# A change to a kernel

A Trainium2 kernel in raw Bass for eight cores. Each change is traced through the code before it is run; then its result is given, and at the end why.

## The inputs

From the reference program:

~~~python
D_MODEL = 1024
BATCH = 16
SEQ = 2048
DEPTH = 1
HEAD_DIM = 64
HEADS_PER_GROUP = 4
DILATION_GROUPS = ((128, 1), (512, 4), (2048, 16))
N_ATT_GROUPS = len(DILATION_GROUPS)
N_ATT_HEADS = N_ATT_GROUPS * HEADS_PER_GROUP
ATT_WIDTH = N_ATT_HEADS * HEAD_DIM
ATT_OUT_WIDTH = HEADS_PER_GROUP * HEAD_DIM
BLOCK = 128
POOL_WINDOWS = (2, 4, 8, 16)
N_POOL_GROUPS = len(POOL_WINDOWS)
POOL_WIDTH = D_MODEL
POOL_GROUP_WIDTH = POOL_WIDTH // N_POOL_GROUPS
IN_WIDTH = 3 * ATT_WIDTH + POOL_WIDTH + 2 * D_MODEL
D_FF = -(-8 * D_MODEL // (3 * 256)) * 256
N_ADA = 6
DEEPNORM_ALPHA = (2.0 * DEPTH) ** 0.25
DEEPNORM_BETA = (8.0 * DEPTH) ** -0.25
LN_EPS = 1e-5
kernel_name = "hybrid_dilated_attn_pool_deepnorm_adaln"
def setup_inputs(seed: int = 0) -> dict:
    key = jax.random.key(seed)
    ks = jax.random.split(key, 20)
    f32 = jnp.float32
    nrm = lambda k, shape, s: jax.random.normal(k, shape, f32) * s
    w_in = nrm(ks[3], (DEPTH, D_MODEL, IN_WIDTH), D_MODEL ** -0.5)
    w_in = w_in.at[:, :, 2 * ATT_WIDTH:3 * ATT_WIDTH].multiply(DEEPNORM_BETA)
    return {
        "x": nrm(ks[0], (BATCH, SEQ, D_MODEL), 1.0),
        "c": nrm(ks[1], (BATCH, D_MODEL), 1.0),
        "w_ada": nrm(ks[2], (DEPTH, D_MODEL, N_ADA * D_MODEL), 0.5 * D_MODEL ** -0.5),
        "b_ada": nrm(ks[4], (DEPTH, N_ADA * D_MODEL), 0.02),
        "w_in": w_in,
        "w_branch_att": nrm(ks[5], (DEPTH, ATT_OUT_WIDTH, D_MODEL), ATT_OUT_WIDTH ** -0.5),
        "w_pool_group": nrm(ks[6], (DEPTH, N_POOL_GROUPS, POOL_GROUP_WIDTH, POOL_GROUP_WIDTH), POOL_GROUP_WIDTH ** -0.5),
        "pool_scale": 1.0 + nrm(ks[7], (DEPTH, POOL_WIDTH), 0.1),
        "w_branch_pool": nrm(ks[8], (DEPTH, POOL_WIDTH, D_MODEL), POOL_WIDTH ** -0.5),
        "w_out": nrm(ks[9], (DEPTH, D_MODEL, D_MODEL), DEEPNORM_BETA * D_MODEL ** -0.5),
        "ln1_g": 1.0 + nrm(ks[10], (DEPTH, D_MODEL), 0.02),
        "ln1_b": nrm(ks[11], (DEPTH, D_MODEL), 0.02),
        "w_gate": nrm(ks[12], (DEPTH, D_MODEL, D_FF), D_MODEL ** -0.5),
        "w_up": nrm(ks[13], (DEPTH, D_MODEL, D_FF), D_MODEL ** -0.5),
        "w_down": nrm(ks[14], (DEPTH, D_FF, D_MODEL), DEEPNORM_BETA * D_FF ** -0.5),
        "ln2_g": 1.0 + nrm(ks[15], (DEPTH, D_MODEL), 0.02),
        "ln2_b": nrm(ks[16], (DEPTH, D_MODEL), 0.02),
    }
~~~

## The kernel

This version passes the check below. Parts that the changes do not touch are left out, as marked.

~~~python
import contextlib
import math
import numpy as np
import concourse.bass as bass
import concourse.mybir as mybir
from concourse.ap import AP
from concourse.bass_utils import run_bass_kernel_spmd
F32 = mybir.dt.float32
BF16 = mybir.dt.bfloat16
ALU = mybir.AluOpType
AF = mybir.ActivationFunctionType
P = 128
D = 1024
KC = 8
S = 2048
HALF = 1024
# ... lines 17 to 25 left out
NW = 6
# ... lines 27 to 38 left out
def const_tables():
# ... lines 40 to 44 left out
    bias = np.empty((128, 12, 256), np.float32)
# ... lines 46 to 67 left out
class Reg:
    __slots__ = ("w", "r")
    def __init__(self):
        self.w = None
        self.r = {}
# ... lines 73 to 78 left out
class Arena:
# ... lines 80 to 85 left out
    def R(self, off, n):
        return self.regs[off // self.gran:(off + n - 1) // self.gran + 1]
    def A(self, off, dims, p0=0, np_=P):
        return AP(self.tensor, p0 * self.pitch + off, [[self.pitch, np_]] + [list(d) for d in dims])
class K:
# ... lines 91 to 94 left out
        self.act = Eng(nc.scalar, self.sem("tl_act"))
        self.dve = Eng(nc.vector, self.sem("tl_dve"))
# ... lines 97 to 100 left out
    def sem(self, name):
        return self.es.enter_context(self.nc.semaphore(name))
    def sb(self, name, shape, dt):
        return self.es.enter_context(self.nc.sbuf_tensor(name, shape, dt))
# ... lines 105 to 131 left out
    def op(self, e, fn, reads=(), writes=()):
        if self.dry:
            return
        self._waits(e, reads, writes)
        e.tl.cnt += 1
        fn().then_inc(e.tl.sem, 1)
        self._record(e.tl, e.tl.cnt, reads, writes)
    def group(self, fns, reads=(), writes=(), inc=True):
        if self.dry:
            return
        e = self.pe
        self._waits(e, reads, writes)
        for fn in fns:
            ins = fn()
        tick = e.tl.cnt + 1
        if inc:
            ins.then_inc(e.tl.sem, 1)
            e.tl.cnt = tick
        self._record(e.tl, tick, reads, writes)
    def dma(self, q, tl, xfers, reads=(), writes=()):
# ... lines 152 to 164 left out
def build_program():
# ... lines 166 to 191 left out
    with contextlib.ExitStack() as es:
        k = K(nc, es)
        PE, ACT, DVE, POOL, SP = k.pe, k.act, k.dve, k.pool, k.sp
        bias_t = k.sb("bias_t", [P, 12, 256], F32)
        bands_t = k.sb("bands_t", [P, 12, 128], BF16)
        corr_t = k.sb("corr_t", [P, 4, 16], F32)
        onesm = k.sb("onesm", [P, P], BF16)
        ones_t = k.sb("ones_t", [P, 64], BF16)
        cT_t = k.sb("cT_t", [P, KC, NB], F32)
        scT_t = k.sb("scT_t", [P, KC, NB], BF16)
        badaT_t = k.sb("badaT_t", [P, 48], F32)
        modT = k.sb("modT", [P, 48, NB], F32)
        prm = k.sb("prm", [P, 5, KC], F32)
        A1 = k.sb("A1", [P, KC, NB], F32)
        A2 = k.sb("A2", [P, KC, NB], F32)
        G2 = k.sb("G2", [P, KC, NB], F32)
        B2 = k.sb("B2", [P, KC, NB], F32)
        GA = k.sb("GA", [P, 2, KC, NB], F32)
        eps_t = k.sb("eps_t", [P, 1], F32)
        watt = k.sb("watt", [P, 2, D], BF16)
        hT = k.sb("hT", [P, KC, S], BF16)
        attT = k.sb("attT", [P, 2, S], BF16)
        wring = k.sb("wring", [P, NW, KC * 256], BF16)
        T1 = k.sb("T1", [P, 8192], F32)
        T2 = k.sb("T2", [P, 8192], BF16)
# ... lines 217 to 222 stand in the diff
        st_t = k.sb("st_t", [P, 5, 512], F32)
        psum = [es.enter_context(nc.psum_tensor(f"ps{i}", [P, 512], F32)) for i in range(8)]
        ps_reg = [Reg() for _ in range(8)]
        ps_held = [False] * 8
        ps_next = [0]
        def new_bank(hold=False):
            for _ in range(16):
                i = ps_next[0]
                ps_next[0] = (i + 1) % 8
                if not ps_held[i]:
                    ps_held[i] = hold
                    return i
            raise RuntimeError("no psum bank")
        def ps_ap(bk, off, dims):
            b_ = psum[bk][:]
            return AP(b_.tensor, b_.offset + off, [[512, P]] + [list(d) for d in dims])
        aT1 = Arena(T1, 8192, 512)
        aT2 = Arena(T2, 8192, 512)
# ... lines 241 to 246 stand in the diff
        T3f_pitch = T3f.ap[0][0]
        sgp = sg_t[:].ap[0][0]
        def t4b(off, dims):
            return AP(T4b.tensor, T4b.offset + off, [[T4b_pitch, P]] + [list(d) for d in dims])
        def actT_ap(fl, off, n):
            return t4b(fl * 1024 + off, [[1, n]])
        def actT_regs(fl, off, n=512):
            return aT4.R((fl * 1024 + off) // 2, n // 2)
        def sg_ap(off, n, p0=0, np_=P):
            return AP(sg_t[:].tensor, sg_t[:].offset + p0 * sgp + off, [[sgp, np_], [1, n]])
        r_hT = [[Reg() for _ in range(4)] for _ in range(KC)]
        r_attT = [[Reg() for _ in range(4)] for _ in range(2)]
        r_w = [Reg() for _ in range(NW)]
        r_const = Reg()
        r_c0 = Reg()
        r_sc = Reg()
        r_mp = [Reg() for _ in range(4)]
        r_ones = Reg()
        r_xg = Reg()
        r_m2 = Reg()
        r_sg = [Reg() for _ in range(4)]
        r_t12 = [Reg() for _ in range(4)]
        r_ybs = [Reg() for _ in range(6)]
        r_st = [Reg() for _ in range(5)]
        r_watt = Reg()
        r_bands = Reg()
# ... lines 273 to 285 left out
        def pump():
            if k.dry:
                return
            while ring["free"] and ring["emitted"] < len(plan):
                j = ring["emitted"]
                s = ring["free"].pop(0)
                fn, rds = plan[j]
# ... lines 293 to 297 left out
        def wload(fn, rds=()):
# ... lines 299 to 312 left out
        def wv(slot, kk, c0, n):
            if slot >= NW:
                return hT[:, slot - NW, kk * 256 + c0: kk * 256 + c0 + n]
            return wring[:, slot, kk * 256 + c0: kk * 256 + c0 + n]
# ... lines 317 to 320 left out
        def mm_group(bank, cols, pairs, reads, inc=True):
            n = len(pairs)
            fns = [lambda lhsT=lhsT, rhs=rhs, i=i: nc.tensor.matmul(
# ... lines 324 to 326 left out
        def run(units, bg=None, per=1):
            for u in units:
                u()
                for _ in range(per):
                    if bg:
                        bg.pop(0)()
# ... lines 333 to 351 left out
        def mod_unit(it):
            rm = r_mp[it % 4] if it < 8 else r_m2
            sl = wload(wfull(w_ada[it]), [r_xg] if it == 8 else ())
            bk = new_bank()
            fns = []
# ... lines 357 to 363 left out
            j0 = 2 * it
# ... lines 365 to 380 left out
        def s0_first():
# ... lines 382 to 389 left out
            def load(tt, after):
                rds = [] if k.dry else [ring["landed"][after]]
                src = xT[0].rearrange("(k p) t -> p k t", p=P)[:, :, tt * 512:(tt + 1) * 512]
# ... lines 393 to 401 left out
            def mod(tt, m):
                src, regs = stage(tt, m)
# ... lines 404 to 447 left out
        def qk_units(ph, eng=None):
# ... lines 449 to 451 left out
            units = []
            for tt in range(4):
                for mc in range(2):
                    def u(mc=mc, tt=tt):
                        if mc == 0 and tt == 0:
                            st["s"] = wload(wfull(w_qk[ph]), [r_xg] if ph == 1 else ())
                        sl = st["s"]
                        bk = new_bank()
                        mm_group(bk, (0, 512), [(wv(sl, kk, mc * 128, 128), hT[:, kk, tt * 512:(tt + 1) * 512]) for kk in range(KC)],
                                 reads=[r_w[sl]] + [r_hT[kk][tt] for kk in range(KC)])
                        o = base + mc * 2048
                        if g == 0:
                            src, dst = psum[bk][:, :], aT2.A(o + 512 * tt, [[1, 512]])
                            regs = aT2.R(o + 512 * tt, 512)
                        elif g == 1:
                            src, dst = ps_ap(bk, 0, [[1, 4], [4, 128]]), aT2.A(o + 128 * tt, [[512, 4], [1, 128]])
                            regs = aT2.R(o, 2048)
                        else:
                            src, dst = ps_ap(bk, 0, [[1, 16], [16, 32]]), aT2.A(o + 32 * tt, [[128, 16], [1, 32]])
                            regs = aT2.R(o, 2048)
                        copy_evac(eng or k.evac_eng(), dst, src, 0.125 if mc == 0 else None, [ps_reg[bk]], regs)
                        if mc == 1 and tt == 3:
                            wfree(sl)
                    units.append(u)
            return units
        def v_units(g, eng=None):
            st = {}
            units = []
            for pr in range(8):
                def u(pr=pr):
                    if pr == 0:
                        st["s"] = wload(wfull(w_v[g]))
                    sv = st["s"]
                    gb = 2 * pr
                    bk = new_bank()
                    for j in range(2):
                        ts = tok_slice(g, gb + j)
                        tts = sorted(set([ts.start // 512, (ts.stop - 1) // 512])) if g == 0 else range(4)
                        mm_group(bk, (j * 256, j * 256 + 256), [(hT[:, kk, ts], wv(sv, kk, 0, 256)) for kk in range(KC)],
                                 reads=[r_w[sv]] + [r_hT[kk][t_] for kk in range(KC) for t_ in tts], inc=(j == 1))
                    copy_evac(eng or k.evac_eng(), aT3.A(gb * 256, [[1, 512]]), psum[bk][:, :], None, [ps_reg[bk]], aT3.R(gb * 256, 512))
                    if pr == 7:
                        wfree(sv)
                units.append(u)
            return units
        def pt_ap(sidx, rel, dims):
            if sidx < 8:
                return aT3.A(4096 + sidx * 512 + rel, dims)
            return t4b(4096 + (sidx - 8) * 512 + rel, dims)
        def pt_regs(sidx):
            if sidx < 8:
                return aT3.R(4096 + sidx * 512, 512)
            return aT4.R(2048 + (sidx - 8) * 256, 256)
        def att_parts(ph):
# ... lines 506 to 509 left out
            qkr = aT2.R(qo, 4096)
            def scores(pr):
                gb2 = 2 * pr
                ws = [256 if ((gb2 + j) % nb) < nb - 1 else 128 for j in range(2)]
                sbk = [new_bank(), new_bank()]
                fns = []
                for j in range(2):
                    gb = gb2 + j
                    for e_ in range(2):
                        kT = aT2.A(ko + gb * 128, [[1, 128]], p0=64 * e_, np_=64)
                        qT = aT2.A(qo + gb * 128, [[1, ws[j]]], p0=64 * e_, np_=64)
# ... lines 521 to 544 stand in the diff
                fns, rds = [], [r_ones]
                def acc(e_, col, lh, rh, first, final):
                    fns.append(lambda: nc.tensor.matmul(psum[ob][64 * e_:64 * e_ + 64, col:col + 128], lh, rh, start=first, stop=final))
                for j in range(2):
                    gb = gb2 + j
                    keys = [(gb, pr, j * 256)]
                    if gb % nb > 0:
                        keys.insert(0, (gb - 1, pr - 1, 384) if j == 0 else (gb - 1, pr, 128))
                    for (kb, kp, rel) in keys:
                        rds += aT3.R(kb * 256, 256) + pt_regs(kp % NPT) + pt_regs(NPT + kp % NPT)
                    for den in range(2):
                        for i, (kb, kp, rel) in enumerate(keys):
                            for e_ in range(2):
                                lh = ones_t[:] if den else aT3.A(kb * 256 + (2 * hp + e_) * 64, [[1, 64]])
                                acc(e_, den * 256 + j * 128, lh, pt_ap(NPT * e_ + kp % NPT, rel, [[1, 128]]), i == 0, i == len(keys) - 1)
                k.group(fns, reads=rds, writes=[ps_reg[ob]])
                src = ps_ap(ob, 0, [[256, 2], [1, 256]])
                o = 2 * hp * 2048
                if g == 0:
                    dst = aT1.A(o + 128 * gb2, [[2048, 2], [1, 256]])
                    aregs = aT1.R(o + 128 * gb2, 256) + aT1.R(o + 2048 + 128 * gb2, 256)
                    copy_evac(ACT if pr % 2 == 0 else DVE, dst, src, None, [ps_reg[ob]], aregs)
                    return
                if g == 1:
                    t0 = 512 * (gb2 % 4) + gb2 // 4
                    dst = aT1.A(o + t0, [[2048, 2], [4, 256]])
                    aregs = aT1.R(o + t0, 1024) + aT1.R(o + 2048 + t0, 1024)
                else:
                    src = ps_ap(ob, 0, [[256, 2], [128, 2], [1, 128]])
# ... lines 574 to 590 left out
        def att_all(fills):
            parts = [att_parts(ph) for ph in range(6)]
            vnext = {ph: v_units(ph // 2 + 1, ACT) for ph in (1, 3)}
            for t in range(26):
                fill = list(fills[t])
# ... lines 596 to 606 left out
                    ph, sp = divmod(t, 4)
                    for pr in (2 * sp, 2 * sp + 1):
                        post += parts[ph][0](pr)
                n = max(len(fill), 1)
                for i in range(max(n, len(post))):
                    if i < len(post):
                        post[i]()
                    if i < len(fill):
                        fill[i]()
        def p1_proj_units(pg_, hf):
# ... lines 617 to 623 stand in the diff
                def u(gi=gi, grp=grp):
                    if gi == 0:
                        st["s"] = wload(wfull(w_pi[pg_]))
                    sp_ = st["s"]
                    bk = new_bank()
                    for j, tau in enumerate(grp):
                        tk0 = t0 + 128 * (tau - 1)
                        mm_group(bk, (j * 256, j * 256 + 256),
                                 [(hT[:, kk, tk0:tk0 + 128], wv(sp_, kk, 0, 256)) for kk in range(KC)],
# ... lines 633 to 638 stand in the diff
            return units
        def p1_band_units(pg_, hf):
            wpool = POOL_W[pg_]
            ui = pg_ % 2
            units = []
            for cc in range(2):
                for tq in range(2):
                    def u(cc=cc, tq=tq):
                        pc = 2 * pg_ + cc
# ... lines 648 to 655 stand in the diff
                            opening = hf == 0 and tau == 1
# ... lines 657 to 663 stand in the diff
                            k.op(DVE, lambda: nc.vector.tensor_tensor(
                                aT2.A(pc * 1024, [[1, 16]]), psum[bk][:, 0:16], corr_t[:, pg_, :], ALU.mult),
                                reads=[ps_reg[bk], r_const], writes=regs)
                    units.append(u)
            return units
        def p1_units(hf):
            pr_ = [p1_proj_units(g, hf) for g in range(4)]
            bd = [p1_band_units(g, hf) for g in range(4)]
            return pr_[0] + pr_[1] + bd[0] + pr_[2] + bd[1] + pr_[3] + bd[2] + bd[3]
        def fold_units():
            ybp = ybs_t[:].ap[0][0]
            def wpg_ap(ec, g, c0):
                return AP(ybs_t[:].tensor, ybs_t[:].offset + ec * 1024 + g * 256 + c0, [[ybp, P], [1, 128]])
            def fetch():
                k.dma(SP, tl_pg, [(sg_ap(0, 2048), w_pgT.rearrange("p a g c -> p (a g c)"))], writes=r_sg)
            def prep():
                for ec in range(2):
                    for g in range(4):
                        o = ec * 1024 + g * 256
                        k.op(DVE, lambda o=o, g=g, ec=ec: nc.vector.tensor_scalar(
                            AP(ybs_t[:].tensor, ybs_t[:].offset + o, [[ybp, P], [1, 256]]), sg_ap(o, 256),
                            prm[:, 4, 2 * g + ec:2 * g + ec + 1], None, ALU.mult),
                            reads=r_sg + [r_const], writes=r_ybs)
            units = [fetch, prep]
            st = {}
            for m2 in range(4):
                for q in range(4):
                    def u(m2=m2, q=q):
                        if q == 0:
                            st["s"] = wload(wfull(w_bp[m2]))
                        sl = st["s"]
                        bk = new_bank()
                        for j in range(2):
                            kk = 2 * q + j
                            g, cc = kk // 2, kk % 2
                            mm_group(bk, (j * 256, j * 256 + 256),
                                     [(wpg_ap(ec, g, cc * 128), wv(sl, 2 * g + ec, 0, 256)) for ec in range(2)],
                                     reads=[r_w[sl]] + r_ybs, inc=(j == 1))
                        stg = u_t[:, m2 % 2, 0:8, :]
                        copy_evac(ACT, stg[:, 2 * q:2 * q + 2, :], psum[bk][:, :].rearrange("p (a c) -> p a c", c=256), None,
                                  [ps_reg[bk]], [aU[m2 % 2]])
                        if q == 3:
                            wfree(sl)
                            k.dma(SP, tl_f[m2 % 2], [(wfold[m2], stg)], reads=[aU[m2 % 2]], writes=[r_fold[m2]])
# ... lines 708 to 710 left out
        stat = {}
        def stats_feed(key, m, c0, w):
            yoff = m * 1024 + c0
            yreg = aT1.R(yoff, w)
            ysrc = aT1.A(yoff, [[1, w]])
            i0 = 2 * (feed["n"] % 3)
            feed["n"] += 1
            k.op(ACT, lambda: nc.scalar.copy(ybs_t[:, i0, 0:w], ysrc), reads=yreg, writes=[r_ybs[i0]])
            k.op(ACT, lambda: nc.scalar.activation(ybs_t[:, i0 + 1, 0:w], ysrc, AF.Square), reads=yreg, writes=[r_ybs[i0 + 1]])
            feed["q"].append((key, m, i0, w))
            while len(feed["q"]) > 2:
                stats_pe()
        def stats_pe():
            key, m, i0, w = feed["q"].pop(0)
            if m == 0:
                stat[key] = (new_bank(hold=True), new_bank(hold=True))
            for j in range(2):
                bk = stat[key][j]
                k.group([lambda bk=bk, j=j: nc.tensor.matmul(psum[bk][:, 0:w], onesm[:], ybs_t[:, i0 + j, 0:w], start=(m == 0), stop=(m == KC - 1))],
                        reads=[r_ybs[i0 + j], r_ones], writes=[ps_reg[bk]])
        def stats_flush():
            while feed["q"]:
                stats_pe()
        def ln_moments(key, si, w=512):
            bm, bq = stat[key]
            s1 = 2 + 2 * si
            k.op(ACT, lambda: nc.scalar.copy(st_t[:, s1, 0:w], psum[bm][:, 0:w]), reads=[ps_reg[bm]], writes=[r_st[s1]])
            k.op(ACT, lambda: nc.scalar.activation(st_t[:, 0, 0:w], psum[bm][:, 0:w], AF.Square), reads=[ps_reg[bm]], writes=[r_st[0]])
        def ln_rstd(key, si, w=512):
            bm, bq = stat[key]
            s0 = 1 + 2 * si
            k.op(DVE, lambda: nc.vector.tensor_tensor(st_t[:, 0, 0:w], psum[bq][:, 0:w], st_t[:, 0, 0:w], ALU.subtract),
                 reads=[ps_reg[bq], r_st[0]], writes=[r_st[0]])
            k.op(ACT, lambda: nc.scalar.activation(st_t[:, 0, 0:w], st_t[:, 0, 0:w], AF.Ln, bias=eps_t[:, 0:1]),
                 reads=[r_st[0], r_ones], writes=[r_st[0]])
# ... lines 746 to 751 stand in the diff
            k.op(DVE, lambda: nc.vector.tensor_tensor(yap, yap, st_t[:, 2 + 2 * si, 0:w], ALU.subtract),
                 reads=yreg + [r_st[2 + 2 * si]], writes=yreg)
        def ln_scale(m, c0, w, si):
            yoff = m * 1024 + c0
            yap, yreg = aT1.A(yoff, [[1, w]]), aT1.R(yoff, w)
            k.op(DVE, lambda: nc.vector.tensor_tensor(yap, yap, st_t[:, 1 + 2 * si, 0:w], ALU.mult),
                 reads=yreg + [r_st[1 + 2 * si]], writes=yreg)
        def ln1_chunk(b, m, tt):
            ln_scale(m, tt * 512, 512, tt)
            yoff = m * 1024 + tt * 512
            k.op(ACT, lambda: nc.scalar.activation(
                h2ap(m, tt), aT1.A(yoff, [[1, 512]]), AF.Identity, bias=sc(B2, m, b), scale=sc(G2, m, b)),
                reads=aT1.R(yoff, 512) + [r_m2], writes=h2regs(m, tt))
        def ln1_steps(b, tt):
            cen = [lambda m=m: ln_center(m, tt * 512, 512, tt) for m in range(KC)]
            fin = [lambda m=m: ln1_chunk(b, m, tt) for m in range(KC)]
            out = [cen[0]]
            for m in range(KC):
                if m + 1 < KC:
                    out.append(cen[m + 1])
                out.append(fin[m])
            return out
        def x1_chunks(tt):
            def mk(m):
                def f():
                    yoff = m * 1024 + tt * 512
                    yap, yreg = aT1.A(yoff, [[1, 512]]), aT1.R(yoff, 512)
                    k.op(ACT, lambda: nc.scalar.activation(yap, yap, AF.Identity, bias=prm[:, 1, m:m + 1], scale=prm[:, 0, m:m + 1]),
                         reads=yreg + [r_const], writes=yreg)
                return f
# ... lines 782 to 788 stand in the diff
                     reads=yreg + [r_const], writes=yreg)
                oi = oix[0]
# ... lines 791 to 798 stand in the diff
        def d1_units(b, hf):
            t0 = hf * HALF
            st = {}
            units = []
            for m in range(KC):
                for tt in range(2):
                    def u(m=m, tt=tt):
                        m2, mi = m // 2, m % 2
                        if mi == 0 and tt == 0:
                            st["a"] = wload(wfull(w_ga[m2]))
# ... lines 809 to 811 left out
                        tk = slice(t0 + tt * 512, t0 + tt * 512 + 512)
                        hrd = [r_hT[kk][2 * hf + tt] for kk in range(KC)]
                        b_ga = new_bank()
                        mm_group(b_ga, (0, 512), [(wv(sga, kk, mi * 128, 128), hT[:, kk, tk]) for kk in range(KC)], reads=[r_w[sga]] + hrd)
                        b_gb = new_bank()
                        mm_group(b_gb, (0, 512), [(wv(sgb, kk, mi * 128, 128), hT[:, kk, tk]) for kk in range(KC)], reads=[r_w[sgb]] + hrd)
                        b_a = new_bank()
                        mm_group(b_a, (0, 512), [(watt[:, kc, m * 128:(m + 1) * 128], attT[:, kc, tk]) for kc in range(2)],
                                 reads=[r_watt] + [r_attT[kc][2 * hf + tt] for kc in range(2)])
                        b_b = new_bank()
                        mm_group(b_b, (0, 512), [(wv(sbp, kk, mi * 128, 128), aT2.A(kk * 1024 + tt * 512, [[1, 512]])) for kk in range(KC)],
                                 reads=[r_w[sbp]] + [r_ for kk in range(KC) for r_ in aT2.R(kk * 1024 + tt * 512, 512)])
# ... lines 824 to 826 left out
                        si = 2 * (tt % 2)
# ... lines 828 to 841 left out
        def x_loads(b, hf):
            t0 = hf * HALF
            for m in range(KC):
                k.dma(SP, tl_y[m], [(aT1.A(m * 1024, [[1, HALF]]), xT[b, m * P:(m + 1) * P, t0:t0 + HALF])], writes=aT1.R(m * 1024, 1024))
        def y_step(bk, gsel, m, b, c0, w=512):
            yoff = m * 1024 + c0
# ... lines 848 to 854 left out
                def u():
                    if tt == 0 and m % 2 == 0:
                        st[m // 2] = wload(wfull(w_out[m // 2]))
                    so, mi = st[m // 2], m % 2
                    bk = new_bank()
                    mm_group(bk, (0, 512), [(wv(so, kk, mi * 128, 128), aT3.A(kk * 1024 + tt * 512, [[1, 512]])) for kk in range(KC)],
                             reads=[r_w[so]] + [r_ for kk in range(KC) for r_ in aT3.R(kk * 1024 + tt * 512, 512)])
                    if tt == 1 and mi == 1:
                        wfree(so)
                    y_step(bk, 0, m, b, tt * 512)
                    stats_feed((b, 1, tt), m, tt * 512, 512)
                return u
            return [[mk(tt, m) for m in range(KC)] for tt in range(2)]
        def f1_unit(b, f0, fl, tt, st):
            def u():
                c = fl // 2
                if ("g", c) not in st:
                    st["g", c] = wload(wfull(w_gate[(f0 + fl) // 2]))
                    st["u", c] = wload(wfull(w_up[(f0 + fl) // 2]))
                sgt, sup = st["g", c], st["u", c]
                fo = ((f0 + fl) % 2) * 128
                h2r = [r_ for kk in range(KC) for r_ in h2regs(kk, tt)]
                bg = new_bank()
                mm_group(bg, (0, 512), [(wv(sgt, kk, fo, 128), h2ap(kk, tt)) for kk in range(KC)], reads=rw(sgt) + h2r)
                bu = new_bank()
                mm_group(bu, (0, 512), [(wv(sup, kk, fo, 128), h2ap(kk, tt)) for kk in range(KC)], reads=rw(sup) + h2r)
                f1_close(fl, tt, st, bg, bu)
            return u
        def f1_close(fl, tt, st, bg, bu):
# ... lines 884 to 889 left out
            si = six[0]
# ... lines 891 to 893 left out
        def h2ap(kk, tt):
            return aT2.A(kk * 1024 + tt * 512, [[1, 512]])
        def h2regs(kk, tt):
            return aT2.R(kk * 1024 + tt * 512, 512)
        def f2_unit(b, nf, m, c0, slots, free, w=512):
            def u():
                sd, mi = slots[m // 2], m % 2
                bk = new_bank()
                mm_group(bk, (0, w), [(wv(sd, kf, mi * 128, 128), actT_ap(kf, c0, w)) for kf in range(nf)],
                         reads=[r_w[sd]] + [r_ for kf in range(nf) for r_ in actT_regs(kf, c0, w)])
                if free:
                    wfree(sd)
                y_step(bk, 1, m, b, c0, w)
# ... lines 907 to 910 left out
        def f1_block(b, f0, fls, tt, st, pre):
            banks, slots = [], []
            for fl in fls:
                c = fl // 2
                if ("g", c) not in st:
                    st["g", c] = wload(wfull(w_gate[(f0 + fl) // 2]))
                    st["u", c] = wload(wfull(w_up[(f0 + fl) // 2]))
                for nm in ("g", "u"):
                    banks.append(new_bank())
                    slots.append((st[nm, c], ((f0 + fl) % 2) * 128))
# ... lines 921 to 930 stand in the diff
            t0 = hf * HALF
            last = b == NB - 1 and hf == 1
            if hf == 1:
                run(p1_units(1), bg, 1)
            while bg:
                bg.pop(0)()
            x_loads(b, hf)
            run(d1_units(b, hf))
            da, db = d2_units(b)
            ca, cb = ln1_steps(b, 0), ln1_steps(b, 1)
            run(da)
            run(db[:2])
            ln_moments((b, 1, 0), 0)
            db[2]()
            ln_rstd((b, 1, 0), 0)
            ca.pop(0)()
            run(db[3:8], ca, 2)
            x1 = x1_chunks(0) + x1_chunks(1)
            for fgi, (f0, f1) in enumerate(FGROUPS[:-1] if last else FGROUPS):
                nf = f1 - f0
                st = {("need", c): 4 for c in range(nf // 2)}
                if fgi == 0:
                    f1_block(b, f0, (0, 1, 2), 0, st, {
                        3: ca + [stats_flush],
                        5: [lambda: ln_moments((b, 1, 1), 1), lambda: ln_rstd((b, 1, 1), 1)]})
                    run([f1_unit(b, f0, 3 + i, 0, st) for i in range(3)], cb, 4)
                    f1_block(b, f0, (0, 1, 2), 1, st, {3: cb})
                    bg = x1
                    run([f1_unit(b, f0, 3 + i, 1, st) for i in range(3)], bg, 3)
                    while len(bg) > 4:
                        bg.pop(0)()
                else:
                    order = [(fl + i, tt) for fl in range(0, nf, 2) for tt in range(2) for i in range(2)]
                    run([f1_unit(b, f0, fl, tt, st) for fl, tt in order], bg, 1)
                slots = {}
                if fgi < len(FGROUPS) - 1:
                    for m2 in range(4):
                        slots[m2] = wload(down_load(f0, f1, m2))
                        run([f2_unit(b, nf, 2 * m2 + mi, tt * 512, slots, mi == 1 and tt == 1) for mi in range(2) for tt in range(2)], bg, 1)
                    if fgi == 0 and hf == 1 and b + 1 < NB:
                        bg = s0_early(b + 1)
                    if fgi == 0 and last:
                        bg = closing_loads(FGROUPS[-1][0])
                elif not last:
                    while bg:
                        bg.pop(0)()
                    bg = ln2_steps(b, t0, 0, 512, 0)
                    for tt in range(2):
                        for m in range(KC):
# ... lines 980 to 995 stand in the diff
            return [mk(q, src[f0 // 2 + i]) for i in range(4) for q, src in ((i, w_gate), (4 + i, w_up))]
        def closing_group(b, t0, bg):
            f0, f1 = FGROUPS[-1]
            nf = f1 - f0
            st = {("need", c): -1 for c in range(4)}
            for c in range(4):
                st["g", c], st["u", c] = NW + c, NW + 4 + c
            slots = {}
            run([f1_unit(b, f0, fl, 0, st) for fl in range(nf)], bg, 1)
            while bg:
                bg.pop(0)()
            for m in range(KC):
# ... lines 1008 to 1022 stand in the diff
                    f2_unit(b, nf, m, c0, slots, False, 256)()
                    stats_feed((b, 2, 1 + q), m, c0, 256)
                    if q == 0:
                        if bg:
                            bg.pop(0)()
                    else:
                        if m == 1:
                            ln_moments((b, 2, 1), 1, 256)
                        elif m == 2:
                            ln_rstd((b, 2, 1), 1, 256)
                            bg = ln2_steps(b, t0, 512, 256, 1)
                        elif m > 2:
                            bg.pop(0)()
                            bg.pop(0)()
            stats_flush()
            ln_moments((b, 2, 2), 0, 256)
            ln_rstd((b, 2, 2), 0, 256)
            return bg + ln2_steps(b, t0, 768, 256, 0)
        def seq_body(b, bg):
# ... lines 1042 to 1099 left out
            run(bd[2] + bd[3], bg, 1)
            bg = half_body(b, 0, bg)
            return half_body(b, 1, bg)
        def emit_all():
# ... lines 1104 to 1108 left out
            while bg:
                bg.pop(0)()
        k.dry = True
        emit_all()
        k.dry = False
        ps_next[0] = 0
        for i_ in range(8):
            ps_held[i_] = False
        k.flip = 0
        for lst in (six, oix):
# ... lines 1119 to 1124 stand in the diff
            nc.sync.wait_ge(tl.sem, tl.cnt)
    return nc
_NC_CACHE = {}
def _get_nc():
    if 0 not in _NC_CACHE:
        _NC_CACHE[0] = build_program()
    return _NC_CACHE[0]
def make_in_maps(inputs):
    f = lambda a: np.ascontiguousarray(np.asarray(a, dtype=np.float32))
    x = f(inputs["x"])
    c = f(inputs["c"])
    vecT = lambda v, n: np.asarray(v, np.float32).reshape(n, P).T
    bias, bands, corr = const_tables()
# ... lines 1138 to 1141 left out
    q, kk, v = w_in[:, 0:768], w_in[:, 768:1536], w_in[:, 1536:2304]
    qk = np.concatenate([np.concatenate([q[:, 128 * i:128 * i + 128], kk[:, 128 * i:128 * i + 128]], axis=1) for i in range(6)], axis=1)
# ... lines 1144 to 1175 left out
~~~

## The check

Each version is built for the chip and then run in the instruction-level simulator with its race detector on. The run must end, and the outputs must be finite and agree with the reference within bounds. A version can fail by a data race, a semaphore race, a deadlock, NaN or inf, wrong values, a read of memory that it has not written, or a refusal by the build. The simulator fills memory that was never written with NaN and refuses most reads of bytes that still belong to an earlier tile.

## Change 1, to the kernel above

~~~diff
--- before.py
+++ after.py
@@ -217,6 +217,7 @@
         T3 = k.sb("T3", [P, 8192], BF16)
         T4 = k.sb("T4", [P, 4096], F32)
         u_t = k.sb("u_t", [P, 2, 9, 256], BF16)
+        uh_t = k.sb("uh_t", [P, 4, 256], BF16)
         sg_t = k.sb("sg_t", [P, 4, 512], F32)
         t12_t = k.sb("t12_t", [P, 4, 512], F32)
         ybs_t = k.sb("ybs_t", [P, 6, 512], BF16)
@@ -241,6 +242,7 @@
         aT3 = Arena(T3, 8192, 128)
         aT4 = Arena(T4, 4096, 256)
         aU = [Reg(), Reg()]
+        r_uh = [Reg() for _ in range(4)]
         T4b = T4[:].bitcast(BF16)
         T4b_pitch = T4b.ap[0][0]
         T3f = T3[:].bitcast(F32)
@@ -521,24 +523,26 @@
                         fns.append(lambda kT=kT, qT=qT, e_=e_, j=j: nc.tensor.matmul(
                             psum[sbk[e_]][:, j * 256:j * 256 + ws[j]], kT, qT, start=True, stop=True))
                 k.group(fns, reads=qkr, writes=[ps_reg[sbk[0]], ps_reg[sbk[1]]])
-                def soft(e_):
+                def soft(e_, exps):
                     h = g * 4 + 2 * hp + e_
                     sidx = NPT * e_ + pr % NPT
                     ti = e_ + 2 * (pr % 2)
                     treg = aT4.R(ti * 512, 512)
                     preg = pt_regs(sidx)
                     segs = [(0, 2, ws[0])] if ws[0] == ws[1] else [(0, 1, ws[0]), (1, 1, ws[1])]
-                    for (j0, nj, w) in segs:
+                    for (j0, nj, w) in (() if exps else segs):
                         tmp = aT4.A(ti * 512 + j0 * 256, [[256, nj], [1, w]])
                         src = ps_ap(sbk[e_], j0 * 256, [[256, nj], [1, w]])
                         bsrc = bias_t[:, h:h + 1, 0:w].broadcast_to([P, nj, w])
                         k.op(DVE, lambda tmp=tmp, src=src, bsrc=bsrc: nc.vector.tensor_tensor(tmp, src, bsrc, ALU.add),
                              reads=[ps_reg[sbk[e_]], r_const], writes=treg)
-                    for (j0, nj, w) in segs:
+                    for (j0, nj, w) in (segs if exps else ()):
                         tmp = aT4.A(ti * 512 + j0 * 256, [[256, nj], [1, w]])
                         pt = pt_ap(sidx, j0 * 256, [[256, nj], [1, w]])
                         k.op(ACT, lambda pt=pt, tmp=tmp: nc.scalar.activation(pt, tmp, AF.Exp), reads=treg, writes=preg)
-                return [lambda: soft(0), lambda: soft(1)]
+                soft(0, False)
+                soft(1, False)
+                return [lambda: soft(0, True), lambda: soft(1, True)]
             def out(pr):
                 gb2 = 2 * pr
                 ob = new_bank()
@@ -617,7 +621,7 @@
             t0 = hf * HALF
             ui = pg_ % 2
             st = {}
-            taus = list(range(1 if hf == 0 else 0, 9))
+            taus = list(range(1, 9))
             grps = [taus[i:i + 2] for i in range(0, len(taus), 2)]
             units = []
             for gi, grp in enumerate(grps):
@@ -633,6 +637,8 @@
                                  reads=[r_w[sp_]] + [r_hT[kk][tk0 // 512] for kk in range(KC)], inc=(j == len(grp) - 1))
                     copy_evac(k.evac_eng(), u_t[:, ui, grp[0]:grp[0] + len(grp), :],
                               psum[bk][:, 0:256 * len(grp)].rearrange("p (a c) -> p a c", c=256), None, [ps_reg[bk]], [aU[ui]])
+                    if hf == 0 and gi == len(grps) - 1:
+                        k.op(ACT, lambda: nc.scalar.copy(uh_t[:, pg_, :], u_t[:, ui, 8, :]), reads=[aU[ui]], writes=[r_uh[pg_]])
                     if gi == len(grps) - 1:
                         wfree(sp_)
                 units.append(u)
@@ -648,8 +654,9 @@
                         bk = new_bank()
                         fns = []
                         def mm(c0, n, tau, band, first, final):
+                            src = uh_t[:, pg_, cc * 128:(cc + 1) * 128] if tau == 0 else u_t[:, ui, tau, cc * 128:(cc + 1) * 128]
                             fns.append(lambda: nc.tensor.matmul(
-                                psum[bk][:, c0:c0 + n], u_t[:, ui, tau, cc * 128:(cc + 1) * 128], bands_t[:, pg_ * 3 + band, 0:n],
+                                psum[bk][:, c0:c0 + n], src, bands_t[:, pg_ * 3 + band, 0:n],
                                 start=first, stop=final))
                         for s_ in range(4):
                             tau = 1 + 4 * tq + s_
@@ -657,7 +664,7 @@
                             mm(s_ * 128, 128, tau, 2 if opening else 0, True, opening)
                             if not opening:
                                 mm(s_ * 128, 16, tau - 1, 1, False, True)
-                        k.group(fns, reads=[aU[ui], r_bands], writes=[ps_reg[bk]])
+                        k.group(fns, reads=[aU[ui], r_uh[pg_], r_bands], writes=[ps_reg[bk]])
                         regs = aT2.R(pc * 1024 + tq * 512, 512)
                         copy_evac(k.evac_eng(), aT2.A(pc * 1024 + tq * 512, [[1, 512]]), psum[bk][:, :], 1.0 / wpool, [ps_reg[bk]], regs)
                         if hf == 0 and tq == 0:
@@ -746,6 +753,57 @@
             k.op(ACT, lambda: nc.scalar.activation(st_t[:, s0, 0:w], st_t[:, 0, 0:w], AF.Exp, scale=-0.5), reads=[r_st[0]], writes=[r_st[s0]])
             ps_held[bm] = False
             ps_held[bq] = False
+        t12b = t12_t[:].bitcast(BF16)
+        pfeed = {"n": 0, "q": []}
+        def pair_buf(i, j):
+            return ybs_t[:, 2 * i + j, :] if i < 3 else t12b[:, i - 3, 512 * j:512 * j + 512]
+        def pair_regs(i):
+            return r_ybs[2 * i:2 * i + 2] if i < 3 else [r_t12[i - 3]]
+        def pair_feed(key, m, c0):
+            yoff = m * 1024 + c0
+            yreg = aT1.R(yoff, 512)
+            ysrc = aT1.A(yoff, [[1, 512]])
+            i0 = pfeed["n"] % 7
+            pfeed["n"] += 1
+            k.op(ACT, lambda: nc.scalar.copy(pair_buf(i0, 0), ysrc), reads=yreg, writes=pair_regs(i0))
+            k.op(ACT, lambda: nc.scalar.activation(pair_buf(i0, 1), ysrc, AF.Square), reads=yreg, writes=pair_regs(i0))
+            pfeed["q"].append((key, m, i0))
+            if len(pfeed["q"]) > 4:
+                pair_pe(3)
+        def pair_pe(n):
+            fns, rds, wrs = [], [r_ones], []
+            for _ in range(n):
+                key, m, i0 = pfeed["q"].pop(0)
+                if m == 0:
+                    stat[key] = new_bank(hold=True)
+                bk = stat[key]
+                for j in range(2):
+                    fns.append(lambda bk=bk, j=j, m=m, i0=i0: nc.tensor.matmul(
+                        psum[bk][64 * j:64 * j + 64, :], onesm[:, 0:64], pair_buf(i0, j), start=(m == 0), stop=(m == KC - 1)))
+                rds += pair_regs(i0)
+                wrs.append(ps_reg[bk])
+            k.group(fns, reads=rds, writes=wrs)
+        def pair_flush():
+            if pfeed["q"]:
+                pair_pe(len(pfeed["q"]))
+        def pair_moments(key, si):
+            bk = stat[key]
+            s1 = 2 + 2 * si
+            mean = psum[bk][0:64, :]
+            k.op(ACT, lambda: nc.scalar.activation(st_t[64:128, 0, :], mean, AF.Square), reads=[ps_reg[bk]], writes=[r_st[0]])
+            for p0 in (0, 64):
+                k.op(ACT, lambda p0=p0: nc.scalar.copy(st_t[p0:p0 + 64, s1, :], mean), reads=[ps_reg[bk]], writes=[r_st[s1]])
+        def pair_rstd(key, si):
+            bk = stat[key]
+            s0 = 1 + 2 * si
+            var = st_t[64:128, 0, :]
+            k.op(DVE, lambda: nc.vector.tensor_tensor(var, psum[bk][64:128, :], var, ALU.subtract),
+                 reads=[ps_reg[bk], r_st[0]], writes=[r_st[0]])
+            k.op(ACT, lambda: nc.scalar.activation(var, var, AF.Ln, bias=eps_t[64:128, 0:1]),
+                 reads=[r_st[0], r_ones], writes=[r_st[0]])
+            for p0 in (0, 64):
+                k.op(ACT, lambda p0=p0: nc.scalar.activation(st_t[p0:p0 + 64, s0, :], var, AF.Exp, scale=-0.5), reads=[r_st[0]], writes=[r_st[s0]])
+            ps_held[bk] = False
         def ln_center(m, c0, w, si):
             yoff = m * 1024 + c0
             yap, yreg = aT1.A(yoff, [[1, w]]), aT1.R(yoff, w)
@@ -782,7 +840,6 @@
             return [mk(m) for m in range(KC)]
         def ln2_steps(b, t0, c0, w, si):
             def fin(m):
-                ln_scale(m, c0, w, si)
                 yoff = m * 1024 + c0
                 yap, yreg = aT1.A(yoff, [[1, w]]), aT1.R(yoff, w)
                 k.op(ACT, lambda: nc.scalar.activation(yap, yap, AF.Identity, bias=prm[:, 3, m:m + 1], scale=prm[:, 2, m:m + 1]),
@@ -791,8 +848,17 @@
                 oix[0] = (oi + 1) % 8
                 k.dma(SP, tl_o[oi], [(outT[b, m * P:(m + 1) * P, t0 + c0:t0 + c0 + w], yap)], reads=yreg)
             out = []
-            for m in range(KC):
-                out += [lambda m=m: ln_center(m, c0, w, si), lambda m=m: fin(m)]
+            for m in range(KC + 1):
+                def one(m=m):
+                    if m > 0:
+                        fin(m - 1)
+                    if m < KC:
+                        ln_center(m, c0, w, si)
+                def two(m=m):
+                    ln_scale(m, c0, w, si)
+                out.append(one)
+                if m < KC:
+                    out.append(two)
             return out
         oix = [0]
         six = [0]
@@ -921,10 +987,15 @@
             for kk in range(KC):
                 for f in pre.get(kk, ()):
                     f()
-                for bk, (sl, fo) in zip(banks, slots):
-                    k.group([lambda bk=bk, sl=sl, fo=fo: nc.tensor.matmul(
-                        psum[bk][:, :], wv(sl, kk, fo, 128), h2ap(kk, tt), start=(kk == 0), stop=(kk == KC - 1))],
-                        reads=[r_w[sl]] + h2regs(kk, tt), writes=[ps_reg[bk]], inc=(kk == KC - 1))
+                if kk < KC - 2:
+                    for bk, (sl, fo) in zip(banks, slots):
+                        k.group([lambda bk=bk, sl=sl, fo=fo: nc.tensor.matmul(
+                            psum[bk][:, :], wv(sl, kk, fo, 128), h2ap(kk, tt), start=(kk == 0), stop=False)],
+                            reads=[r_w[sl]] + h2regs(kk, tt), writes=[ps_reg[bk]], inc=False)
+            for bk, (sl, fo) in zip(banks, slots):
+                k.group([lambda bk=bk, sl=sl, fo=fo, kk=kk: nc.tensor.matmul(
+                    psum[bk][:, :], wv(sl, kk, fo, 128), h2ap(kk, tt), start=False, stop=(kk == KC - 1)) for kk in (KC - 2, KC - 1)],
+                    reads=[r_w[sl]] + h2regs(KC - 2, tt) + h2regs(KC - 1, tt), writes=[ps_reg[bk]])
             for i, fl in enumerate(fls):
                 f1_close(fl, tt, st, banks[2 * i], banks[2 * i + 1])
         def half_body(b, hf, bg):
@@ -980,16 +1051,16 @@
                             if tt == 0 and m % 2 == 0:
                                 slots[m // 2] = wload(down_load(f0, f1, m // 2))
                             f2_unit(b, nf, m, tt * 512, slots, tt == 1 and m % 2 == 1)()
-                            stats_feed((b, 2, tt), m, tt * 512, 512)
-                            if tt == 1 and m == 1:
-                                ln_moments((b, 2, 0), 0)
-                            if tt == 1 and m == 2:
-                                ln_rstd((b, 2, 0), 0)
-                            if tt == 1 and m >= 3:
+                            pair_feed((b, 2, tt), m, tt * 512)
+                            if tt == 1 and m == 3:
+                                pair_moments((b, 2, 0), 0)
+                            if tt == 1 and m == 4:
+                                pair_rstd((b, 2, 0), 0)
+                            if tt == 1 and m >= 5:
                                 bg.pop(0)()
             if last:
                 return closing_group(b, t0, bg)
-            return [lambda: None, stats_flush, lambda: ln_moments((b, 2, 1), 1), lambda: ln_rstd((b, 2, 1), 1)] + bg + ln2_steps(b, t0, 512, 512, 1)
+            return [lambda: None, pair_flush, lambda: pair_moments((b, 2, 1), 1), lambda: pair_rstd((b, 2, 1), 1)] + bg + ln2_steps(b, t0, 512, 512, 1)
         def closing_loads(f0):
             def mk(q, src):
                 return lambda: k.dma(POOL, tl_h[q], [(hT[:, q, :].rearrange("p (k c) -> p k c", c=256), src)], writes=r_hT[q])
@@ -1008,15 +1079,18 @@
                 if m % 2 == 0:
                     slots[m // 2] = wload(down_load(f0, f1, m // 2))
                 f2_unit(b, nf, m, 0, slots, False)()
-                stats_feed((b, 2, 0), m, 0, 512)
+                pair_feed((b, 2, 0), m, 0)
             units = [f1_unit(b, f0, fl, 1, st) for fl in range(nf)]
             units[0]()
-            stats_flush()
-            ln_moments((b, 2, 0), 0)
+            pair_flush()
+            pair_moments((b, 2, 0), 0)
             units[1]()
-            ln_rstd((b, 2, 0), 0)
+            pair_rstd((b, 2, 0), 0)
             bg = ln2_steps(b, t0, 0, 512, 0)
-            run(units[2:], bg, 2)
+            for u in units[2:]:
+                u()
+                bg.pop(0)()
+                bg.pop(0)()
             for q in range(2):
                 c0 = 512 + 256 * q
                 for m in range(KC):
@@ -1119,6 +1193,8 @@
             lst[0] = 0
         feed["n"] = 0
         feed["q"] = []
+        pfeed["n"] = 0
+        pfeed["q"] = []
         stat.clear()
         emit_all()
         for tl in tl_o:
~~~

### Trace

1. The hunks in order.
- New SBUF tensor `uh_t` [P,4,256] bf16 and `r_uh`.
- `soft` is split: the DVE adds are issued inside `scores`, and the Exp halves are returned.
- `taus` is always 1..8. At hf 0 the last group copies `u_t[:, ui, 8, :]` into `uh_t[:, pg_, :]`. Band matmuls read `uh_t` for tau 0.
- New `pair_*` functions: 7 buffers in `ybs_t` and `t12_t`, one held PSUM bank per key, `st_t` halves.
- `ln2_steps` goes from 16 to 17 steps, with `ln_scale` separate and `fin` delayed.
- `f1_block` issues kk 6 and 7 per bank after the loop.
- `half_body` and `closing_group` call `pair_*`, in `half_body` at new values of m. `pfeed` is reset after the dry pass.

2. Does `uh_t` fit? It adds 2048 bytes per partition. In bytes: bias_t 12288, bands_t 3072, corr_t 256, onesm 256, ones_t 128, badaT_t 192, prm 160, eps_t 4, watt 4096, hT 32768, attT 8192, wring 24576, T1 32768, T2 16384, T3 16384, T4 16384, u_t 9216, uh_t 2048, sg_t 8192, t12_t 8192, ybs_t 6144, st_t 10240 give 211940. With NB = 16/8 = 2: cT_t 64, scT_t 32, modT 384, four times 64, GA 128 give 864. The total is 212804. The Trainium skill, "SBUF — State Buffer", gives about 208 KiB usable after the descriptor scratch, which is 212992 bytes. The total fits with very little to spare. Rounding eps_t up to 32 bytes adds 28.

3. `soft`. In `att_all`, `post += parts[ph][0](pr)` runs for pr = 2sp and 2sp+1, so four adds come before four Exps. `ti = e_ + 2 * (pr % 2)` takes 0, 1, 2, 3, so no add overwrites an unread tmp. The Exps of step t are all issued in step t's `post` loop, before the adds of step t+1, whose `writes=treg` waits on them. The score banks are now read before any fill unit calls `new_bank`. Each Exp carries `reads=treg`, which orders it after its add.

4. Is `uh_t` written before tau 0 reads it? At hf 0, `opening` is true for tau 1 and skips `tau - 1`, so tau 0 is read only at hf 1. The last group is [7, 8], and the copy follows its evacuation with `reads=[aU[ui]]`. Tau 8 at hf 0 covers tokens 896..1023. The old tau 0 at hf 1 had `tk0 = 1024 - 128 = 896`, so the data is the same. A later projection into the same `ui` writes `aU[ui]` and so waits on the copy. The rewrite for b = 1 waits on the band reads through `r_uh[pg_]`. The printed `seq_body` tail has `run(bd[2] + bd[3], bg, 1)` before `half_body(b, 0, bg)`, but the lines that call the hf 0 projections are left out.

5. The pair ring. Feeds n = 0..3 only queue. At n = 4 the queue holds 5 and `pair_pe(3)` takes m 0..2. At n = 7 it takes m 3..5. At tt 1, m 2 it takes tt 0 m 6 and 7 and tt 1 m 0. At tt 1, m 5 it takes tt 1 m 1..3. Four entries remain for `pair_flush`. At most 5 of the 7 buffers are pending, so `pfeed["n"] % 7` never lands on an unread one. `t12b[:, i - 3, ...]` has 1024 bf16 per row, which holds both j. The group reads `pair_regs(i0)`. `pair_moments((b, 2, 0), 0)` at m 3 comes after the group issued at m 2, and 16 feeds per half leave the queue empty after the flush.

6. Can another user of `t12_t` or `ybs_t` overwrite a pending buffer? Feeds run only in the last F group. The returned list runs `pair_flush` second, in the first background slots of the next phase, and `while bg` drains it before `d1_units`. The bodies of `y_step` and `f1_close` are left out. In `closing_group`, one `f1_unit` runs with m 6 and 7 pending. Three earlier halves gave 48 feeds, so n = 54 and 55 select i0 = 5 and 6, `t12b` rows 2 and 3. The printed `f1_close` line is `si = six[0]`; its buffer is not printed, so no overwrite is shown.

7. Do the two accumulation groups in one bank clash? j = 0 writes partitions 0..63 and j = 1 writes 64..127, both with `start=(m == 0)`. The Trainium skill, "PSUM — Partial Sum Buffer", states that a first matmul clears bits only over the quadrants it writes, and that groups in different quadrants of one bank are independent. These are column tiles of one row tile, which may share a bank. The output has 512 columns, one bank. The bank is held from m 0 until `ps_held[bk] = False` in `pair_rstd`, after its reads are recorded. In the m 2 group both keys' banks appear in `wrs`.

8. Partitions in `pair_moments` and `pair_rstd`. The Square reads PSUM 0..63 and writes `st_t[64:128, 0, :]`. The Exp reads 64..127 and writes 0..63. Both shifts are between quadrant starts with 64 partitions; the Trainium skill does not say whether ScalarE allows such a shift. The subtract has one PSUM and one SBUF input, both starting at 64. The Ln bias `eps_t[64:128, 0:1]` starts with `var`. The mean and rstd slots are filled on both halves by `for p0 in (0, 64)`. Only the upper half of slot 0 is read, and the Square writes it. The DVE bank read also reads `r_st[0]` from the Square, but not the two copies that follow it. In `half_body` a whole `f2_unit` with `y_step` lies between them; in the returned list they are adjacent background items. `ln_moments` avoided this by issuing the Square last. Here the copies read quadrants 0 and 1 while the DVE reads quadrants 2 and 3, and the PSUM page cited in step 7 allows concurrent access in different quadrants.

9. `ln2_steps` order: center 0, scale 0, then fin 0 with center 1, and so on to fin 7. Every chunk still gets center, scale and affine, chained by `yreg`. In `half_body` pops start at m 5, after rstd at m 4, and 14 steps carry over. They run after `pair_rstd((b, 2, 1), 1)`, which writes slots 0 and 3, while they read slots 1 and 2.

10. Pops in `closing_group`. `closing_loads` brings 4 weight pairs, so nf = 8 and `units[2:]` has 6 units. Twelve unguarded pops from 17 leave 5, which q = 0 drains through `if bg`, before `ln_moments((b, 2, 2), 0, 256)` reuses slot 2. At q = 1, m 3..7 pop 10 of 17, and the remaining 7 are returned.

11. `f1_block`. The `pre` keys 3 and 5 still run inside the loop, so `ca` and `cb` finish h2 before kk 6 and 7 are issued. Six fresh banks plus two held ones make 8, as before. Each bank's final group increments, since `inc` defaults to true. Groups with `inc=False` record tick cnt+1, met by the next incrementing group, which in `pre` is a stats matmul later on the PE queue; matmuls complete in program order.

12. No printed line leads to a failure. The open points are the narrow SBUF margin, the ScalarE partition shift and the unprinted `f1_close` buffer. The riskiest new access is the DVE read of `psum[bk][64:128, :]` beside the ACT copies of `psum[bk][0:64, :]`, which the disjoint partition slices close. The forecast is a pass.

Verdict before the run: it passes the check (chance of passing: 66 in 100).

### Result

The version passed the check. It also gave the right result on a Trainium2 chip.

## Why change 1 passed

A near version failed with a data race:

~~~text
PsumBankConflict: PSUM bank conflict (core 0): DVE READ(ps5) and the earlier Activation READ(ps5) both use PSUM bank 5, partitions 0-31, and nothing orders them: the earlier instruction is Activation instruction #212 and engine DVE is only synchronized with Activation instructions through #210.
Prior Instruction I-3285 : ACT TensorCopy out=[dt.bfloat16@uh_t_set:[[1024, 128], [1, 256]]] in=[dt.float32@ps5_set+256:[[512, 128], [1, 256]]]  update:S[tl_act]++1
Current Instruction I-3283 : DVE TensorCopy out=[dt.bfloat16@u_t_set+1792:[[4608, 128], [1, 512]]] in=[dt.float32@ps5_set:[[512, 128], [1, 512]]]  update:S[tl_dve]++1
~~~

From that version to this one:

~~~diff
--- before.py
+++ after.py
@@ -639,5 +639,5 @@
                               psum[bk][:, 0:256 * len(grp)].rearrange("p (a c) -> p a c", c=256), None, [ps_reg[bk]], [aU[ui]])
                     if hf == 0 and gi == len(grps) - 1:
-                        k.op(ACT, lambda: nc.scalar.copy(uh_t[:, pg_, :], psum[bk][:, 256:512]), reads=[ps_reg[bk]], writes=[r_uh[pg_]])
+                        k.op(ACT, lambda: nc.scalar.copy(uh_t[:, pg_, :], u_t[:, ui, 8, :]), reads=[aU[ui]], writes=[r_uh[pg_]])
                     if gi == len(grps) - 1:
                         wfree(sp_)
~~~

The exposed place was the new copy that fills `uh_t` in the last hf 0 projection group, tau [7, 8]. It follows `copy_evac(k.evac_eng(), u_t[:, ui, grp[0]:grp[0] + len(grp), :], ...)`, which may run on DVE and reads the whole bank. The passing line takes `u_t[:, ui, 8, :]` from SBUF with `reads=[aU[ui]]`. The evacuation writes that region, so the copy is ordered after it and makes no PSUM access.

The near version copied `psum[bk][:, 256:512]` with `reads=[ps_reg[bk]]`. The copy and the evacuation were then both readers of `ps_reg[bk]`, and the message shows that nothing ordered them. I-3285 is the ACT copy into `uh_t_set` from `ps5_set+256`. I-3283 is the DVE copy into `u_t_set+1792`, which is 7 × 256, tau 7 of `ui` 0. Both span 128 partitions of bank 5, and DVE was synchronized with ACT only through #210, not #212.

The deciding rule is in the Trainium skill, "PSUM — Partial Sum Buffer": two engines on one bank and quadrant at once collide, even read against read, while different quadrants of a bank may be accessed together. The message agrees, naming partitions 0-31. The same rule clears `pair_rstd`: the reads and writes recorded for its DVE read of `psum[bk][64:128, :]` do not order it after the ACT copies of `psum[bk][0:64, :]`, but they use other quadrants.

The trace in hindsight. Step 4 decided it: it named `reads=[aU[ui]]` as what orders the `uh_t` copy, though it never raised the bank conflict that an SBUF source avoids. Step 8 closed the pair bank by quadrants. One remark in step 8 is false: `ln_moments` did not avoid the conflict by issuing the Square last. Its ACT reads use bank `bm`, while the DVE read in `ln_rstd` uses `bq`, another bank, so no order was needed there. Step 3's four adds and four Exps count `soft` calls; where `ws[0]` and `ws[1]` differ, each call issues two, which leaves its argument intact. Step 2 rested on NB = 2, which is not printed, and on the usable size; step 4 rested on left-out `seq_body` lines; step 6 left the `f1_close` buffer open; step 10 took nf = 8 from the four weight pairs. The pass and the correct chip result settle that the tensors fit in SBUF (not the size of the margin itself), that the ScalarE shifts between partitions 0..63 and 64..127 work, and that the pending `t12b` rows 2 and 3 do no harm.

To carry over. When a change adds a second consumer of a matmul result, check whether it reads the PSUM bank on a different engine from the evacuation, over the same quadrants, with only a read recorded on both sides. Reading the evacuated SBUF copy under its region gives the order.
